# A change to a kernel

A Trainium2 kernel in Tile. Each change is traced through the code before it is run; then its result is given, and at the end why.

## The inputs

From the reference program:

~~~python
D_MODEL = 1024
BATCH = 1
SEQ = 128
DEPTH = 1
DEC_BATCH = 1
DEC_SEQ = 1024
PAST_LEN = 256
GRID_W = 64
MIX_W = D_MODEL
FOURIER_W = D_MODEL // 4
FOURIER_HEADS = 4
FOURIER_DH = FOURIER_W // FOURIER_HEADS
MLSTM_W = 3 * D_MODEL // 8
MLSTM_HEADS = 4
MLSTM_DH = MLSTM_W // MLSTM_HEADS
S5_W = MIX_W - FOURIER_W - MLSTM_W
S5_GROUP_CH = 16
S5_GROUPS = S5_W // S5_GROUP_CH
S5_STATE = 64
N_GATES = 2 * 2 * MLSTM_HEADS
P_IN = FOURIER_W + 3 * MLSTM_W + N_GATES + MLSTM_W + S5_W
D_FF = -(-8 * D_MODEL // (3 * 256)) * 256
CHUNK = 128
EPS = 1e-6
kernel_name = "hybrid_fnet_mlstm_s5_prefix_dit_step"
F32 = jnp.float32
~~~

The reference program's inputs, by name, type and shape:

~~~text
x_prompt: float32 [1, 128, 1024]
x_sample: float32 [1, 1024, 1024]
state_mlstm_C: float32 [1, 1, 2, 4, 96, 96]
state_mlstm_n: float32 [1, 1, 2, 4, 96]
state_mlstm_m: float32 [1, 1, 2, 4]
state_s5_re: float32 [1, 1, 2, 24, 64]
state_s5_im: float32 [1, 1, 2, 24, 64]
c: float32 [1, 1024]
c_ctx: float32 [1024]
w_ada: float32 [1, 1024, 6144]
b_ada: float32 [1, 6144]
norm1_w: float32 [1, 1024]
norm2_w: float32 [1, 1024]
w_in: float32 [1, 1024, 2192]
b_gates: float32 [1, 16]
w_fourier: float32 [1, 256, 256]
mlstm_norm_w: float32 [1, 384]
s5_lambda_re: float32 [1, 2, 24, 64]
s5_lambda_im: float32 [1, 2, 24, 64]
s5_log_step: float32 [1, 2, 24]
s5_b_re: float32 [1, 24, 64, 16]
s5_b_im: float32 [1, 24, 64, 16]
s5_c_re: float32 [1, 24, 16, 64]
s5_c_im: float32 [1, 24, 16, 64]
s5_d: float32 [1, 24, 16]
w_glu: float32 [1, 384, 768]
w_out: float32 [1, 1024, 1024]
w_gate: float32 [1, 1024, 2816]
w_up: float32 [1, 1024, 2816]
w_down: float32 [1, 2816, 1024]
norm_f: float32 [1024]
~~~

## The kernel

This version passes the check below. Parts that the changes do not touch are left out, as marked.

~~~python
from bisect import bisect_left
from collections import defaultdict
from contextlib import ExitStack
import numpy as np
import concourse.bass as bass
import concourse.tile as tile
from concourse import mybir
from concourse._compat import with_exitstack
F32 = mybir.dt.float32
F32R = mybir.dt.float32r
BF16 = mybir.dt.bfloat16
AF = mybir.ActivationFunctionType
# ... lines 13 to 16 left out
D = 1024
NT = 9
NTOK = 1152
NB = 3
BL = 384
H = 4
DH = 96
G = 24
HG = 2
NS = G // HG
NP = 146
# ... lines 28 to 74 left out
class Pool:
    def __init__(self, w, pool, bufs):
        self.w, self.pool, self.bufs, self.hist, self.kept = w, pool, bufs, defaultdict(list), {}
    def place(self, shape, dt, name, bufs=None):
        self.kept[name] = self.tile(shape, dt, name, bufs=bufs)
    def tile(self, shape, dt, name, tag=None, bufs=None):
        if (tag or name) in self.kept:
            return self.kept.pop(tag or name)
        n = self.bufs if bufs is None else bufs
        t = self.pool.tile(shape, dt, name=name, tag=tag or name, bufs=n)
        h = self.hist[tag or name]
        h.append(t.tensor.name)
        if len(h) > n:
            self.w.free[h[-1]] = self.w.last.get(h[-1 - n], 0.0)
        return t
class Weaver:
# ... lines 91 to 94 left out
        self.done, self.streams, self.order = set(), {}, {}
        self.banks, self.idle = banks, {i: 0.0 for i in range(8)}
        self.held, self.fed = {}, {}
# ... lines 98 to 105 left out
    def slot(self, busy, t, cost):
# ... lines 107 to 109 left out
        first, begin = i, min(t, busy[i][0]) if i < len(busy) else t
# ... lines 111 to 132 left out
    def has(self, *names):
        return lambda: all(n in self.done for n in names)
    def bank(self, *shapes, keep=0):
        yield lambda: len(self.idle) >= len(shapes) + keep
        out = []
        for sh in shapes:
            i = min(self.idle, key=self.idle.get)
            t = self.banks.tile(sh, F32, name=f"bank{i}", tag=f"bank{i}", bufs=1)
            self.free[t.tensor.name] = self.idle.pop(i)
            self.held[t.tensor.name] = i
            out.append(t)
        return out
    def give(self, *tiles):
        for t in tiles:
            n = t.tensor.name
            self.idle[self.held.pop(n)] = self.last.get(n, 0.0)
    def add(self, name, gen, prio):
        self.streams[name] = [gen, None]
        self.order[name] = prio
# ... lines 152 to 167 left out
    def run(self, *until):
        while not all(n in self.done for n in until):
            best = None
            for name in sorted(self.streams, key=self.order.get):
                h = self.head(name)
                if isinstance(h, Either):
                    h = [min(h, key=lambda s: self.start(s) + s.cost)]
                if h is not None:
                    t = self.start(h[0] if isinstance(h, list) else h)
                    if best is None or t < best[0] - 1.0:
                        best = (t, name, h)
            if best is None:
                if any(self.head(n) is not None for n in list(self.streams)) or all(n in self.done for n in until):
                    continue
                raise RuntimeError(f"streams are stuck: {list(self.streams)}")
            for s in best[2] if isinstance(best[2], list) else [best[2]]:
                self.emit(s)
            self.streams[best[1]][1] = None
@with_exitstack
def tile_trunk(ctx, tc, I, O, dbg=None):
# ... lines 188 to 190 left out
    V, S, P_, T, Q = (Engine(k, e) for k, e in zip("VSPTQ", (nc.vector, nc.scalar, nc.gpsimd, nc.tensor, nc.sync)))
    VP = object()
    wv = Weaver(ctx.enter_context(tc.tile_pool(name="pp", bufs=1, space=PSUM)))
    has, bank, give, add, run, done = wv.has, wv.bank, wv.give, wv.add, wv.run, wv.done
    def show(name, ap):
        if dbg is not None and name in dbg:
            t = nc.dram_tensor("dbg_" + name, tuple(ap.shape), F32, kind="ExternalOutput").ap()
            nc.sync.dma_start(t, ap if ap.dtype == F32 else ap.bitcast(F32))
    def pool(stack, name, bufs=1, side=None):
        return Pool(wv, stack.enter_context(tc.tile_pool(name=name, bufs=bufs, side=side, reuse_waits="tile")), bufs)
    const = pool(ctx, "const")
    small = pool(ctx, "small", 2)
    dram = ctx.enter_context(tc.tile_pool(name="dram", bufs=1, space=DRAM))
    def mm3(out, lh, ll, rh, rl, first, last, upon=False):
        return [T.matmul(out, lh, rl, start=first, stop=False, skip_group_check=upon),
                T.matmul(out, ll, rh, start=False, stop=False, skip_group_check=upon),
                T.matmul(out, lh, rh, start=False, stop=last, skip_group_check=upon)]
    def tt(e, out, a, b, op):
        if e is VP:
            return Either(tt(x, out, a, b, op) for x in (V, P_))
        return e.tensor_tensor(out=out, in0=a, in1=b, op=op)
# ... lines 212 to 216 left out
        return V.scalar_tensor_tensor(out=out, in0=a, scalar=s, in1=b, op0=op0, op1=op1)
    def act(out, a, f, **k):
        return S.activation(out=out, in_=a, func=f, **k)
# ... lines 220 to 222 left out
    def feed(name, items, make, depth):
        f = wv.fed[name] = [[], 0]
        def stream():
            for n, it in enumerate(items):
                yield lambda n=n: n - f[1] < (depth(n) if callable(depth) else depth)
                t = yield from make(it)
                f[0].append(t)
        return stream()
    def take(name):
        f = wv.fed[name]
        yield lambda: len(f[0]) > 0
        return f[0].pop(0)
    def used(name):
        wv.fed[name][1] += 1
# ... lines 237 to 240 left out
        yield lambda n=f[2]: n - f[1] < depth
# ... lines 242 to 251 left out
    def rstd_of(ss, n, width, tag, bufs=None):
# ... lines 253 to 263 left out
    def cst(name, shape, src=None, pl=const, eng=P_):
# ... lines 265 to 273 left out
        return dram.tile(shape, F32, name=n)
# ... lines 275 to 280 left out
    x1_d = scratch("x1_d", [NT, 128, D])
    nit_d = scratch("nit_d", [2, NT, H, 128])
    g_d = scratch("g_d", [2, 2, D])
# ... lines 284 to 303 left out
    AB = [const.tile([128, 4, 2, 2], F32, name=f"AB{i}") for i in range(4)]
    ADA = [(0, 2, 1, 3), (4, 5, 6, 8, 7, 9, 10, 11)]
    def ada_loads(part, raw_of, depth):
        def load(it):
            j, k0 = it
            raw = yield from raw_of()
# ... lines 310 to 361 left out
    def norm_turn(pl):
        cur = []
        def make(it):
            b, k = it
            if k == 0:
                cur[:] = yield from take("xs")
            ps, = yield from bank([128, BL], keep=1)
            yield [T.transpose(ps[:, i * 128:(i + 1) * 128], cur[i][:, k * 128:(k + 1) * 128], ident) for i in range(3)]
            if k == 7:
                for i in range(3):
                    used("x")
            if k % 4 == 0:
                yield has(f"affine0{k // 4}")
            t = pl.tile([128, BL], F32, name="xt", tag="xt", bufs=3)
            ab = AB[k // 4]
            for a, e, st in ([(0, BL, 0)] if b < 2 else [(0, 256, 0), (256, BL, 1)]):
                yield act(t[:, a:e], ps[:, a:e], AF.Identity, scale=ab[:, k % 4, 0, st:st + 1], bias=ab[:, k % 4, 1, st:st + 1])
            give(ps)
            return t
# ... lines 381 to 391 left out
    def load_x(t, c):
        return Q.dma_start(t, I["x_sample"][c * 128:(c + 1) * 128] if c < 8 else I["x_prompt"])
    def norm_first(pl):
        def make(c):
            yield has(("wa24", "wa12", "wa14")[c] if c < 3 else "adafeed")
            x = pl.tile([128, D], F32, name="x", tag="x", bufs=XS)
            yield load_x(x, c)
            return x
        add("xfeed", feed("x", range(NT), make, XS), 4)
        ss = pl.tile([128, NT], F32, name="ss")
        def scale(b):
            xt = []
            for i in range(3):
                x = yield from take("x")
                sq = pl.tile([128, D], BF16, name="sq", bufs=1)
# ... lines 407 to 450 left out
    def wfeed_make(n):
        yield has("wa32")
        raw = wp.tile([128, 8, 128], F32, name="wraw", bufs=2)
        yield Q.dma_start(raw, I["w_feat"][n])
        i = next(wturn) % 2
        hi = wp.tile([128, 8, 128], F32R, name=f"whi{i}")
        lo = wp.tile([128, 8, 128], F32R, name=f"wlo{i}")
        yield from split(raw, hi, lo, P_)
        return hi, lo
    def project(kinds, batch=1):
        tiles = [(kd, g) for kd in kinds for g in range(KINDS[kd][1])]
        for t0 in range(0, len(tiles), batch):
            cur = tiles[t0:t0 + batch]
            ws, sts = [], []
            for b in range(NB):
                yield has(f"x{b}")
                for n, (kd, g) in enumerate(cur):
                    if b == 0:
                        ws.append((yield from take("wfeat")))
                        sts.append(wp.tile([128, 8 * NP], F32, name="st", bufs=2))
                    hi, lo = ws[n]
# ... lines 472 to 477 left out
    def project_out(kinds):
        for _ in range(NB * sum(KINDS[kd][1] for kd in kinds)):
            kd, g, b, st, ps = yield from take("pev")
# ... lines 481 to 496 left out
    def s5_small(pl):
# ... lines 498 to 524 left out
        lr, li, st = sm("lr"), sm("li"), sm("stp")
# ... lines 526 to 534 left out
        yield act(lam8, x, AF.Exp, scale=8.0)
# ... lines 536 to 545 left out
        cs, sn = sm("cs"), sm("sn")
# ... lines 547 to 551 left out
        for i in range(4):
            pr, pi_, pn = sm(f"pwr{i}"), sm(f"pwi{i}"), sm(f"pwn{i}")
# ... lines 554 to 561 left out
        sq = [(cs, sn)]
# ... lines 563 to 577 left out
        yield V.reciprocal(out=den, in_=den)
# ... lines 579 to 626 left out
    def s5_out(pl):
        cw, dd = L5["cw"], L5["dd"]
        for s in range(NS):
# ... lines 630 to 638 left out
            wo = pl.tile([128, 2, HG, 128], F32, name="wo", bufs=2)
# ... lines 640 to 681 left out
    def s5_run(pl, par, x0, fin):
# ... lines 683 to 688 left out
        for pr in range(par, G // 2, 2):
# ... lines 690 to 696 left out
            pS = yield from bank([128, 2, NP], [128, 2, NP], keep=2)
# ... lines 698 to 738 left out
            wo, tm = L5["out", pr]
# ... lines 740 to 766 left out
    avec = ml.tile([128, 2, NT, H], F32, name="avec")
# ... lines 768 to 773 left out
    def vg_feed(pl):
        def make(k0):
            raw = pl.tile([128, 2, 400], F32, name="vraw", bufs=2)
            yield Q.dma_start(raw, I["w_vg"][:, k0:k0 + 2])
            hi = pl.tile([128, 2, 400], F32R, name=f"vhi{k0}")
            lo = pl.tile([128, 2, 400], F32R, name=f"vlo{k0}")
            yield from split(raw, hi, lo, VP)
            return hi, lo
        return feed("vg", range(0, 8, 2), make, 4)
    def vg_project(pl):
        ws = []
# ... lines 785 to 787 left out
        for c in range(NT):
# ... lines 789 to 791 left out
            for k in range(8):
                if c == 0 and k % 2 == 0:
                    ws.append((yield from take("vg")))
                hi, lo = ws[k // 2]
# ... lines 796 to 804 left out
    def mlstm_prep(mp_):
# ... lines 806 to 828 left out
        yield act(e, e, AF.Exp, scale=-1.0)
        yield act(e, e, AF.Ln, bias=1.0)
        yield tt(V, lf, lf, e, ALU.subtract)
        for t in range(2):
            src = [lf[:, :, d, :] if t == 0 else g4[:, :, d, 0, :] for d in range(2)]
# ... lines 834 to 849 left out
        yield V.tensor_tensor_scan(out=bS, data0=one, data1=L[:, 0], initial=0.0, op0=ALU.mult, op1=ALU.add)
        yield V.tensor_tensor_scan(out=mL, data0=L[:, 0], data1=L[:, 1], initial=-3.0e38, op0=ALU.add, op1=ALU.max)
# ... lines 852 to 866 left out
        yield act(it, nm, AF.Exp, bias=mpc)
        fl = L[:, 0]
        yield act(fl, mS, AF.Exp, scale=-1.0)
        for d in range(2):
            yield Q.dma_start(O[4][0, 0, d, :].unsqueeze(1), mS[32 + 64 * d:36 + 64 * d, 127:128])
        pn, = yield from bank([128, 2, 100], keep=1)
        for t, src in ((0, nm), (1, it)):
# ... lines 874 to 889 left out
        for t, (u, src) in enumerate(((mL, fl), (bS, it))):
# ... lines 891 to 907 left out
            return raws.tile([128, 1024], F32, name="fraw").rearrange("p (k j) -> p k j", k=2)
# ... lines 909 to 924 left out
    for n, shape, k in (("wo", [128, 2, HG, 128], 2), ("tm", [128, HG, 128], 2), ("R", [16, HG, 15, 16], 1), ("wi", [128, HG, 2, 128], 2),
                        ("bp0", [128, HG, 8, 16], 1), ("bp1", [128, HG, 8, 16], 1), ("fo", [128, 2, G], 1), ("cf0", [128, G], 1), ("cf1", [128, G], 1)):
# ... lines 927 to 937 left out
        return raws.tile([128, 1024], F32, name="fraw").rearrange("p (k j) -> p k j", k=2)
# ... lines 939 to 953 left out
    def glu_weights(gp, yp):
        def make(k):
            raw = yp.tile([128, 768], F32, name="wgr")
            yield Q.dma_start(raw, I["w_glu"][:, k])
            w = [gp.tile([128, 768], F32R, name=f"wg{i}{k}") for i in range(2)]
            yield from split(raw, w[0], w[1], P_)
            return w
        return feed("gluw", range(3), make, 3)
    def glu_load(gp):
        def make(k):
            yield has(*[f"y{p}" for p in range(4 * k, 4 * k + 4)])
            yT = gp.tile([128, 8, 144], F32, name="yT", bufs=2)
            yield Q.dma_start(yT, y_d[8 * k:8 * k + 8].rearrange("g c t n -> (g c) t n"))
            return yT
        return feed("yT", range(3), make, 2)
    def glu_feed(gp):
        def make(k):
            yT = yield from take("yT")
            yield has(f"xfree{k}")
            y = [unit("t", k, i, "y", (8, 144)) for i in range(2)]
            yield from split(yT, y[0], y[1], V)
            used("yT")
            return (yield from take("gluw")), y
        return feed("glu", range(3), make, 3)
    def glu(gp):
        wy = []
        for b in range(NB):
            ns = slice(48 * b, 48 * b + 48)
            for i in range(3):
                pg = yield from bank([128, 8, 48], [128, 8, 48])
                sg_ = gp.tile([128, 8, 48], F32, name="sgl", bufs=2)
                so = gp.tile([128, 48, 8], F32, name="so", bufs=2)
                for j in (1, 0):
                    cs = slice(384 * j + 128 * i, 384 * j + 128 * i + 128)
# ... lines 988 to 1008 left out
    def kv_feed(pl):
        def make(c):
            yield has("k0", "k1", "k2")
            kc = yield from load_heads(pl, k_d, c, "skc", 2)
            va = yield from load_va(pl, c, "sva", 2)
            return kc, va
        return feed("kc", order, make, 2)
    def kv_weight(pl):
        def make(c):
            kc, va = yield from take("kc")
            yield has("prep")
            pk, = yield from bank([128, H, 96], keep=2)
            yield [T.transpose(pk[:, h], kc[:, h], ident[:96, :96]) for h in range(H)]
            kt = pl.tile([128, H, 96], F32, name="kt", bufs=3)
            yield act(kt, pk, AF.Copy)
            give(pk)
            wvv = pl.tile([128, H, 2, 97], F32, name="wv", bufs=2)
            for d in range(2):
                yield tt(V if d else P_, wvv[:, :, d], va, wvec[:, d, c].unsqueeze(2).to_broadcast([128, H, 97]), ALU.mult)
            used("kc")
            return kt, wvv
        return feed("kw", order, make, 2)
    def mlstm_states(pl):
# ... lines 1032 to 1035 left out
        def decayed(d, c):
            dc = pl.tile([96, H, 97], F32, name="dc", bufs=2)
            g = gcol(d, c)
            yield tt(P_, dc, Cst[d][:, c], ends[:96, 1, g:g + 4].unsqueeze(2).to_broadcast([96, H, 97]), ALU.mult)
            return dc
        hp = [slice(0, 2), slice(2, 4)]
        for c in order:
            kt, wvv = yield from take("kw")
            pkv = yield from bank([96, 2, 2, 97], [96, 2, 2, 97], keep=1)
# ... lines 1045 to 1048 left out
            used("kw")
            if c == 8:
                for d in range(2):
# ... lines 1052 to 1054 left out
                    yield P_.dma_start(O[2][0, 0, d].rearrange("h k e -> k h e"), cn[:, :, 0:96])
                    yield P_.dma_start(O[3][0, 0, d].rearrange("h k -> k h"), cn[:, :, 96])
# ... lines 1057 to 1067 left out
    def fourier(fp):
        fc = {n: fp.tile([128, 128], F32, name=n) for n in ("cch", "sch", "crw", "srw", "nsrw", "ccl", "nscl", "cpr", "nspr")}
        wf = fp.tile([128, 2, 256], F32, name="wf")
        for n in ("cch", "sch"):
            yield Q.dma_start(fc[n], I[n])
        yield Q.dma_start(wf, I["w_four"])
        for n in ("crw", "srw", "nsrw", "ccl", "nscl", "cpr", "nspr"):
            yield Q.dma_start(fc[n], I[n])
        mcs = fp.tile([128, 2, 512], F32, name="mcs")
        for kt in range(2):
            pm, = yield from bank([128, 512], keep=1)
# ... lines 1079 to 1086 left out
        add("zfeed", feed("z", range(9), zload, 3), 20)
        def to_ab(_):
            z = yield from take("z")
            pa, = yield from bank([128, 512], keep=1)
            for kt in range(2):
                yield T.matmul(pa, z[:, kt], mcs[:, kt], start=kt == 0, stop=kt == 1)
            used("z")
# ... lines 1094 to 1097 left out
        add("ab", feed("ab", range(9), to_ab, 2), 29)
        for cl in range(8):
            ab = yield from take("ab")
            pv, = yield from bank([128, 512], keep=1)
# ... lines 1102 to 1105 left out
            used("ab")
# ... lines 1107 to 1117 left out
        yield has("vstore", "ab")
        add("vfeed", feed("v", range(8), vload, 4), 20)
        for b in range(NB):
            yield lambda b=b: len(MF) > b
            po = yield from bank([128, BL], [128, BL], keep=1)
            for i in range(3):
                c = 3 * b + i
                if c < 8:
                    t, cm, sm2 = (yield from take("v")), fc["ccl"], fc["nscl"]
                else:
                    t, cm, sm2 = (yield from take("ab")), fc["cpr"], fc["nspr"]
                for ft in range(2):
                    o = po[ft][:, i * 128:(i + 1) * 128]
                    yield [T.matmul(o, t[:, ft * 128:ft * 128 + 128], cm, start=True, stop=False),
                           T.matmul(o, t[:, 256 + ft * 128:256 + ft * 128 + 128], sm2, start=False, stop=True)]
                if c < 8:
                    used("v")
            for ft in range(2):
                yield from split(po[ft], MF[b][0][:, ft], MF[b][1][:, ft], V)
            give(*po)
            done.add(f"mf{b}")
    VS = 2
    def v_store(fp):
        wv.fed["pv"] = [[], 0]
        for _ in range(8):
            cl, pv = yield from take("pv")
# ... lines 1144 to 1147 left out
    MF = []
    sg = ctx.enter_context(ExitStack())
    gp = pool(sg, "glu")
    with ExitStack() as sy:
# ... lines 1152 to 1157 left out
        run("proj", "ada")
# ... lines 1159 to 1163 left out
        add("vstore", v_store(four), 28)
        add("fourier", fourier(four), 30)
        run("prep", "glufeed")
# ... lines 1167 to 1170 left out
    run("glu", "states")
    sg.close()
    MT = [[unit("t", b, i, "mt", (3, BL)) for i in range(2)] for b in range(NB)]
    front = []
    def mlstm_front(pl):
        nxt = {}
        def loads(c):
            nxt[c] = ((yield from load_heads(pl, q_d, c, "qc", 3)), (yield from load_heads(pl, k_d, c, "kc", 2)),
                      (yield from load_va(pl, c, "va", 3)))
        def nload(c, d):
            nb = pl.tile([128, H, 128], F32, name="nb", bufs=2)
            yield Q.dma_start(nb, nit_d[d, c if d == 0 or c == 8 else 7 - c].unsqueeze(0).to_broadcast([128, H, 128]))
            nxt[c, d] = nb
        yield from loads(0)
        yield from nload(0, 0)
        for c in range(NT):
            if c > 1:
                yield has(f"pn{c - 2}")
            if c + 1 < NT:
                yield from loads(c + 1)
            qc, kc, va = nxt.pop(c)
            out = []
            pS, = yield from bank([128, H, 128], keep=1)
            for h in range(H):
                yield T.matmul(pS[:, h], kc[:, h], qc[:, h], start=True, stop=True)
            for d in range(2):
                if d == 0:
                    yield from nload(c, 1)
# ... lines 1199 to 1210 stand in the diff
            add(f"back{c}", mlstm_back(pl, c), c)
    def mlstm_back(pl, c):
        b, i = divmod(c, 3)
        cs = slice(i * 128, (i + 1) * 128)
        if c > 1:
            yield has(f"m{c - 2}")
        og = pl.tile([128, 3, 128], F32, name="og", bufs=2)
        yield Q.dma_start(og, o_d[:, chunk_slice(c)].rearrange("(i p) t -> p i t", i=3))
        hs = []
        for d, (p, qc, va) in enumerate(front[c]):
            g = gcol(d, c)
            pn = yield from bank(*[[128, H, 97]] * (1 + (c < 8)), keep=1)
# ... lines 1223 to 1245 stand in the diff
            yield act(sq[:, h], hh[:, h], AF.Square, accum_out=s4[:, h:h + 1])
        rr = yield from rstd_of(s4, H, DH, f"r2{c % 2}")
        yield tt(V, hh, hh, rr.unsqueeze(2).to_broadcast([128, H, 96]), ALU.mult)
        pt, = yield from bank([128, 3, 128], keep=1)
        hf = hh.rearrange("p h e -> p (h e)")
        yield [T.transpose(pt[:, j], hf[:, j * 128:(j + 1) * 128], ident) for j in range(3)]
        mt = pl.tile([128, 3, 128], F32, name=f"mt{c % 2}")
        yield tt(V, mt, pt, og, ALU.mult)
        give(pt)
# ... lines 1255 to 1356 stand in the diff
        for i, c in enumerate(cs):
            yield ts(V, x1[c], x1[c], r[:, i:i + 1], ALU.mult)
    def affined(cs, k, t):
        ps, = yield from bank([128, len(cs), 128], keep=1)
        yield [T.transpose(ps[:, i], x1[c][:, k * 128:(k + 1) * 128], ident) for i, c in enumerate(cs)]
        yield has(f"affine1{k // 4}")
        ab, st = AB[2 + k // 4], int(cs[0] == 8)
        yield act(t, ps, AF.Identity, scale=ab[:, k % 4, 0, st:st + 1], bias=ab[:, k % 4, 1, st:st + 1])
        give(ps)
    def norm_h0():
        yield has(*[f"x1_{c}" for c in range(4)])
        yield from scaled(range(4))
        for k in range(8):
            if k % 4 == 0:
                yield has(f"ob{k // 4}")
                Y["12"[k // 4] + "1"] = [unit("f", k // 4, n, "y2", (4, 512)) for n in range(2)]
            t = xw.tile([128, 512], F32, name="xt", bufs=4)
            yield from affined(range(4), k, t)
            hi, lo = Y["12"[k // 4] + "1"]
            yield from split(t, hi[:, k % 4], lo[:, k % 4], V)
        for _ in range(4):
            used("x1")
    def norm_h1():
# ... lines 1380 to 1385 left out
        def unit_of(i, name):
            yield has(f"wo{i}")
            return wo_unit(i, name).rearrange("p (k t) -> p k t", k=4)
        def new(q, *at):
            us = []
            for n, i in enumerate(at):
                us.append((yield from unit_of(i, f"{q}{n}")))
# ... lines 1393 to 1395 left out
        for k in KS:
            b12.append(xw.tile([128, 512], F32, name="xt", bufs=4))
# ... lines 1398 to 1406 left out
        for k in KS:
            yield from affined(range(4, 8), k + 4, b22[:, k])
            if k == 0:
                yield has("obf")
                Y["22"] = [unit("f", 2, n, "y2", (4, 512)) for n in range(2)]
            yield from split(b22[:, k], *[u[:, k] for u in Y["22"]], VP)
        for _ in range(4):
            used("x1")
# ... lines 1415 to 1426 left out
        yield from new("T4", 7, 2)
        for k in KS:
            d, e = (xw.tile([128, 512], F32, name=n, bufs=b) for n, b in (("xd", 2), ("xt", 4)))
            yield tt(VP, d, f("21", k)[0], f("T2", k)[0], ALU.subtract)
            yield tt(VP, e, f("21", k)[1], f("T2", k)[1], ALU.subtract)
            yield tt(VP, d, d, e, ALU.add)
            yield from split(d, *part["T4"][k], VP)
        done.add("T4")
    def norm_p():
        yield has("x1_8", "norm_h0")
        yield from scaled([8])
        YP.extend(unit("t", 0, n, "yp", (8, 128)) for n in range(2))
        for k0 in range(0, 8, 2):
            t = xw.tile([128, 2, 128], F32, name="xtp")
            for k in range(2):
# ... lines 1442 to 1448 stand in the diff
    h_d = [scratch(f"h_d{g}", [7, b - a, 128, 512]) for g, (a, b) in enumerate(GROUPS)]
    hp_d = [scratch(f"hp_d{g}", [3, b - a, 128, 128]) for g, (a, b) in enumerate(GROUPS)]
    for n in ("r0", "r1", "S"):
        wv.fed[n] = [[], 0, 0]
    def weights1():
        def cut(h, raw):
            yield from room(f"r{h}", 1)
            yield has(f"ob{1 + h}")
            rs = [unit("t", 1 + h, n, "r", (4, 2, 128)) for n in range(2)]
            yield from split(raw, *rs, VP)
            push(f"r{h}", rs)
        def fraw():
            t = yield from take("fraw")
            return t.rearrange("p (k d j) -> p k d j", k=4, d=2)
        def part(h):
            raw = yield from fraw()
            yield from cut(h, raw)
            return raw
        def psplit(src):
            yield from room("S", 2)
            s = [fa.tile([128, 4, 128], F32R, name=f"s{n}", bufs=2) for n in "hl"]
            yield from split(src, *s, VP)
            push("S", s)
        for n in range(2 * NG):
            w0 = yield from part(0)
            if n < 2:
                used("fraw")
                w1 = yield from part(1)
                used("fraw")
                continue
            w1 = yield from fraw()
# ... lines 1480 to 1487 left out
            used("fraw")
            yield tt(VP, w1[:, :, 0], w1[:, :, 0], d, ALU.subtract)
            yield from psplit(w1[:, :, 0])
            used("fraw")
    def prod(ps, w, q):
        for k in range(4):
            yield mm3(ps, w[0][:, k], w[1][:, k], Y[q][0][:, k], Y[q][1][:, k], k == 0, k == 3)
    def prompt(bp, h, r):
        yield has("norm_p")
        for k in range(4):
            yield mm3(bp, YP[0][:, 4 * h + k], YP[1][:, 4 * h + k], r[0][:, k], r[1][:, k], h == 0 and k == 0, h == 1 and k == 3)
    def prompt_out(i, up, bp, pg, pl):
        hp = pl.tile([128, 2, 128], F32, name=f"hp{up}")
        if not up:
            yield act(hp, bp, AF.Silu)
            pg.append(hp)
# ... lines 1504 to 1507 left out
    def prompt_store(i, hp, pl):
# ... lines 1509 to 1514 left out
        q = P_ if i == NG - 1 else Q
# ... lines 1516 to 1519 left out
    def gate_up():
# ... lines 1521 to 1523 left out
        for i in range(1, NG):
# ... lines 1525 to 1527 left out
    def first_unit():
        gate, val, pg = {}, {}, []
        for up in range(2):
            r0 = yield from take("r0")
            ab = []
            for d in range(2):
# ... lines 1534 to 1537 left out
                if up:
                    t = xw.tile([128, D], F32, name="xr", bufs=5)
                    ab.append((t[:, 0:512], t[:, 512:1024]))
                else:
                    ab.append([L5["fpu"].tile([128, 512], F32, name="pu", bufs=4) for _ in range(2)])
# ... lines 1543 to 1560 left out
            r1 = yield from take("r1")
# ... lines 1562 to 1564 left out
            bp, = yield from bank([128, 2, 128], keep=1)
            yield from prompt(bp, 0, r0)
            used("r0")
# ... lines 1568 to 1570 left out
            used("r1")
            hp = yield from prompt_out(0, up, bp, pg, L5["fpu"])
        pend.append((0, hp, L5["fpu"]))
# ... lines 1574 to 1578 left out
        yield from put("P1", val[0])
# ... lines 1580 to 1584 left out
    def gate_or_up(i, up, sg, pg):
        r = [(yield from take("r0")), None]
        g, n, _ = where[i]
        if up and i == NG - 1:
# ... lines 1589 to 1591 left out
        def spart(ps, q):
            s = yield from take("S")
            yield from prod(ps, s, q)
            used("S")
        def fresh(name, bufs):
            return L5["ffb"].tile([128, 512], F32, name=name, bufs=bufs)
        def store(m, t):
            yield (P_ if i == NG - 1 else Q).dma_start(h_d[g][MS.index(m), n], t)
        def hsum(m, a, b, op, out=None):
            t = L5["ffb"].tile([128, 512], F32, name="hs", bufs=3) if out is None else out
# ... lines 1602 to 1604 left out
        def hidden(q):
            if q != 1:
                yield from store({3: "P4", 0: "P1", 2: "P2"}[q], sg[q])
# ... lines 1608 to 1612 left out
        def result(q, src):
            if not up:
                sg[q] = fresh("sg", 5)
                yield act(sg[q], src, AF.Silu)
            else:
                yield tt(VP, sg[q], src, sg[q], ALU.mult)
# ... lines 1619 to 1624 left out
        if pend:
            yield from prompt_store(*pend.pop())
        bp, = yield from bank([128, 2, 128], keep=1)
        yield from prompt(bp, 0, r[0])
        used("r0")
# ... lines 1630 to 1646 left out
        bc, = yield from bank([128, 512], keep=1)
        r[1] = yield from take("r1")
# ... lines 1649 to 1657 left out
        used("r1")
# ... lines 1659 to 1666 left out
        if up:
            pend.append((i, hp, L5["ffb"]))
            if i == NG - 1:
                yield from prompt_store(*pend.pop())
    def down_start():
        yield has("last_up")
        raw = [L5["ffb"].tile([128, 512], F32, name=f"{n}raw") for n in "hw"]
        yield Q.dma_start(raw[0], h_d[0][0, 0])
        yield Q.dma_start(raw[1], I["w_down"][1, 0, :, 0:512])
        hs, ws = [[L5["ffb"].tile([128, 512], F32R, name=f"{n}{x}") for x in "hl"] for n in "hw"]
        yield from split(raw[0], *hs, VP)
        yield from split(raw[1], *ws, VP)
        early = []
        yield has("gate_up")
        for t in range(4):
            early.extend((yield from bank([128, 512], keep=1)))
            yield mm3(early[t], *[x[:, chunk_slice(t)] for x in hs], *ws, True, False)
        L5["early"] = early
# ... lines 1685 to 1691 stand in the diff
        run("fourier")
# ... lines 1693 to 1699 stand in the diff
    fa = pool(so_, "ffa", side="right")
    done.add("woB")
    xst, xsa = ctx.enter_context(ExitStack()), ctx.enter_context(ExitStack())
    xw = pool(xst, "xw")
    xa = pool(xsa, "xa")
    ss2 = xw.tile([128, NT], F32, name="ss2")
    add("x1evac", evac_x1(), 9)
    add("x1feed", x1_feed(xw), 19)
    add("norm_h0", norm_h0(), 10)
    add("norm_h1", norm_h1(), 11)
    add("norm_p", norm_p(), 12)
    run("woutfeed")
    add("weights1", weights1(), 21)
    add("gate_up", gate_up(), 50)
    run("out", "x1evac")
    xsa.close()
    L5["fpu"] = pool(so_, "fpu", side="right")
    done.add("fpu")
    run("norm_h1", "norm_p", "unit0")
# ... lines 1719 to 1722 left out
    run("gate_up", "down_start")
# ... lines 1724 to 1730 left out
    acc = [acc_p.tile([128, D], F32, name=f"acc{c}") for c in range(NT)]
    fin_ = pool(dst, "fin")
    nf = fin_.tile([128, D], F32, name="nf")
    g2bc, g2p = (fin_.tile([128, D], F32, name=n) for n in ("g2bc", "g2p"))
    sqd = fin_.tile([128, 512], BF16, name="sqd")
    cols = [slice(0, 512), slice(512, 1024)]
# ... lines 1737 to 1741 left out
    SIZE = [b - a for a, b in GROUPS]
    STEPS = [(m, g) for m in MS for g in range(NGR)]
    PROMPT = {"P2": 1, "P1": 0, "P3": 2, "P7": 0}
    turn = defaultdict(int)
    def ring(name, n, shape, dt=F32):
        i = turn[name] % n
        turn[name] += 1
        return fd.tile(shape, dt, name=f"{name}{i}", bufs=1)
    def hraw_feed():
        def make(it):
            m, g = it
            if it == STEPS[1]:
                yield has("wp0")
            t = ring("hr", 3, [128, 3, 512])[:, 0:SIZE[g]]
            yield Q.dma_start(t, h_d[g][MS.index(m)].rearrange("i p t -> p i t"))
            return t
        return feed("hr", STEPS, make, 3)
    def hp_feed():
        def make(it):
            m, g = it
            yield has("wp1")
            t = ring("hpr", 2, [128, 3, 128])[:, 0:SIZE[g]]
            yield Q.dma_start(t, hp_d[g][PROMPT[m]].rearrange("i p t -> p i t"))
            return t
        return feed("hpr", [it for it in STEPS if it[0] in PROMPT], make, 2)
    def cut3(r, hs, parts=(slice(None),), eng_lo=VP):
        for i in parts:
            yield from split(r[:, i], *[x[:, i] for x in hs], eng_lo)
    def h_ops():
        for m, g in STEPS:
            r = yield from take("hr")
            yield from room("oh", OHS)
            t = ring("oh", OHS, [128, 2, 3, 512], F32R)
            hs = [t[:, x, 0:SIZE[g]] for x in range(2)]
            yield from (cut3(r, hs, (1, 2), V) if (m, g) == STEPS[0] else cut3(r, hs))
            used("hr")
            push("oh", hs)
            done.add(f"oh{turn['oh'] - 1}")
    def hp_ops():
        for m, g in STEPS:
            if m in PROMPT:
                if (m, g) == STEPS[0]:
                    yield has("ow1", "oh1")
                r = yield from take("hpr")
                yield from room("hp", 2)
                t = ring("hp", 2, [128, 2, 3, 128], F32R)
                hs = [t[:, x, 0:SIZE[g]] for x in range(2)]
                yield from split(r, *hs, VP)
                used("hpr")
                push("hp", hs)
    KEEP = {"12": "kt", "22": "k22"}
    LOADS = [(m, q, g) for m, qs in (("P2", ("21",)), ("P5", ("12", "11")), ("P3", ("22",)), ("P1", ("11",)), ("P7", ("12",)), ("P4", ("21",)))
             for g in range(NGR) for q in qs]
    KT, K22 = {}, {}
    def w_feed():
        count = iter(range(len(LOADS)))
        def make(it):
            m, q, g = it
            a, b = GROUPS[g]
            if (m, q) in (("P5", "12"), ("P3", "22")):
                t = fd.tile([128, SIZE[g], 512], F32, name=f"{KEEP[q]}{g}")
            else:
                t = ring("wp", WPS, [128, 3, 512])[:, 0:SIZE[g]]
            yield Q.dma_start(t, I["w_down"][int(q[0]) - 1, a:b, :, cols[int(q[1]) - 1]].rearrange("i p d -> p i d"))
            done.add(f"wp{next(count)}")
            return t
        return feed("wp", LOADS, make, lambda n: WPS + KEPT[n])
    KEPT = [sum((m, q) in (("P5", "12"), ("P3", "22")) for m, q, g in LOADS[:n]) for n in range(len(LOADS))]
    def w_ops():
        for m, g in STEPS:
            kept = False
            if m == "P5":
                KT[g] = yield from take("wp")
            w = KT[g] if m == "P6" else (yield from take("wp"))
            if m == "P5":
                yield tt(VP, KT[g], KT[g], w, ALU.subtract)
                used("wp")
                w, kept = KT[g], True
            elif m == "P3":
                K22[g], kept = w, True
            elif m == "P6":
                yield tt(VP, w, K22[g], w, ALU.subtract)
                kept = True
            elif m == "P7":
                yield tt(VP, w, w, K22[g], ALU.subtract)
            elif m == "P4":
# ... lines 1828 to 1830 left out
            ws = [t[:, x, 0:SIZE[g]] for x in range(2)]
            yield from (cut3(w, ws, (1, 2, 0), V) if (m, g) == STEPS[0] else cut3(w, ws))
            if not kept:
                used("wp")
            push("ow", ws)
            done.add(f"ow{turn['ow'] - 1}")
    BEGIN = {"P2", "P5", "P1"}
    END = {"P2", "P3", "P4"}
    def down():
        pp = {}
        ps = list(L5["early"])
        for m in MS:
            held = []
            def row(t, hs, ws, i, first, last):
                if first:
                    ps[t], = yield from bank([128, 512])
                yield mm3(ps[t], hs[0][:, i, chunk_slice(t)], hs[1][:, i, chunk_slice(t)], ws[0][:, i], ws[1][:, i], first, last, m not in BEGIN)
                if last:
                    push("out", (m, t, ps[t]))
            for g in range(NGR):
                ws = yield from take("ow")
                hs = yield from take("oh")
                if m == MS[-1] and g >= NGR - 2:
                    held.append((g, hs, ws))
                    continue
                for i in range(SIZE[g]):
                    if (m, g, i) != (MS[0], 0, 0):
                        for t in range(4):
                            yield from row(t, hs, ws, i, m in BEGIN and g == i == 0, (g, i) == (NGR - 1, SIZE[-1] - 1))
                if m in PROMPT:
                    j, first = (0, m == "P2") if m in ("P2", "P1") else (1, m == "P3")
# ... lines 1862 to 1899 left out
    def xfeed():
        def make(n):
            yield lambda: n < len(PLACES)
            c, j = PLACES[n]
            x = fin_.tile([128, 512], F32, name="xf", bufs=4)
            yield Q.dma_start(x, x1_d[c][:, cols[j]])
            return x
# ... lines 1907 to 1937 left out
        for cs in [slice(0, D)] if c != 7 else cols:
# ... lines 1939 to 2024 left out
def build(inputs, dbg=None):
    import concourse.bacc as bacc
    nc = bacc.Bacc("TRN2", target_bir_lowering=False, num_devices=1)
    arrays, I = {}, {}
    for name, a in layouts(inputs).items():
        arrays[f"in_{name}_dram"] = a
        I[name] = nc.dram_tensor(f"in_{name}_dram", a.shape, mybir.dt.from_np(a.dtype), kind="ExternalInput").ap()
# ... lines 2032 to 2042 left out
~~~

## The check

Each version is built for the chip and then run in the instruction-level simulator with its race detector on. The run must end, and the outputs must be finite and agree with the reference within bounds. A version can fail by a data race, a semaphore race, a deadlock, NaN or inf, wrong values, a read of memory that it has not written, or a refusal by the build. The simulator fills memory that was never written with NaN and refuses most reads of bytes that still belong to an earlier tile. Tile gives a tile its slot at its first write; tiles of one tag take their slots in the order in which the code first writes them, while other ready work may be reordered; a deadlock over slots is found when the kernel is built.

## Change 1, to the kernel above

~~~diff
--- before.py
+++ after.py
@@ -1199,12 +1199,11 @@
                 elif c + 1 < NT:
                     yield from nload(c + 1, 0)
                 nb = nxt.pop((c, d))
-                e = pl.tile([128, H, 128], F32, name="eD", bufs=2)
+                p = pl.tile([128, H, 128], F32, name=f"P{d}", bufs=2)
                 yield tt(VP, nb, nb, masks[d].unsqueeze(1).to_broadcast([128, H, 128]), ALU.add)
                 for h in range(H):
-                    yield act(e[:, h], nb[:, h], AF.Exp, bias=avec[:, d, c, h:h + 1])
-                p = pl.tile([128, H, 128], F32, name=f"P{d}", bufs=2)
-                yield tt(V, p, e, pS, ALU.mult)
+                    yield act(p[:, h], nb[:, h], AF.Exp, bias=avec[:, d, c, h:h + 1])
+                yield tt(V, p, p, pS, ALU.mult)
                 out.append((p, qc, va))
             give(pS)
             front.append(out)
@@ -1223,23 +1222,22 @@
             for h in range(H):
                 yield [T.matmul(pn[0][:, h], p[:, h], va[:, h], start=True, stop=True)] + ([
                        T.matmul(pn[1][:, h], qc[:, h], Cst[d][:, c, h], start=True, stop=True)] if c < 8 else [])
-            nu = pn[0]
+            nu, so = pl.tile([128, H, 97], F32, name=f"nu{d}"), pn[0]
             if c < 8:
-                nu = pl.tile([128, H, 97], F32, name=f"nu{d}")
                 yield tt(V, nu, pn[1], flr[:, 1, g:g + 4].unsqueeze(2).to_broadcast([128, H, 97]), ALU.mult)
                 yield tt(V, nu, nu, pn[0], ALU.add)
                 give(*pn)
+                so = nu
             r = pl.tile([128, H], F32, name=f"r{c % 2}", bufs=2)
-            yield act(r, nu[:, :, 96], AF.Abs)
+            yield act(r, so[:, :, 96], AF.Abs)
             yield tt(V, r, r, flr[:, 0, g:g + 4], ALU.max)
             yield V.reciprocal(out=r, in_=r)
-            hh = pl.tile([128, H, 96], F32, name=f"h{d}", bufs=2)
-            yield tt(V, hh, nu[:, :, 0:96], r.unsqueeze(2).to_broadcast([128, H, 96]), ALU.mult)
+            yield tt(V, nu[:, :, 0:96], so[:, :, 0:96], r.unsqueeze(2).to_broadcast([128, H, 96]), ALU.mult)
             if c == 8:
                 give(*pn)
-            hs.append(hh)
+            hs.append(nu[:, :, 0:96])
         done.add(f"pn{c}")
-        hh, sq = hs
+        hh, sq = pl.tile([128, H, 96], F32, name="h", bufs=2), hs[0]
         yield tt(VP, hh, hs[0], hs[1], ALU.add)
         s4 = pl.tile([128, H], F32, name=f"s4{c % 2}")
         for h in range(H):
@@ -1255,102 +1253,114 @@
         yield from split(mt, MT[b][0][:, :, cs], MT[b][1][:, :, cs], VP)
         done.add(f"m{c}")
     x1, x1_banks = {}, {}
+    ssh = const.tile([128, 2, NT], F32, name="ssh")
     Y, YP, R2 = {}, [], {}
     def raw_feed():
         yield has("araw1")
         def make(src):
             raw = raws.tile([128, 1024], F32, name="fraw")
-            yield Q.dma_start(raw, src)
+            yield Q.dma_start(raw.rearrange("p (k c) -> p k c", k=2) if len(src.shape) == 3 else raw, src)
             return raw
-        yield from feed("fraw", [I["w_out"][k] for k in range(8)] + [I[n][i, h].rearrange("p k d j -> p (k d j)") for i in range(NG)
+        yield from feed("fraw", [I["w_out"][2 * k:2 * k + 2, :, 512 * j:512 * j + 512].rearrange("k p c -> p k c") for j in range(2) for k in range(4)] + [I[n][i, h].rearrange("p k d j -> p (k d j)") for i in range(NG)
                     for n in ("w_gate", "w_up") for h in range(2)], make, RAWS)
     def wout_feed():
-        def make(k):
+        def make(u):
             raw = yield from take("fraw")
-            if k >= WOA:
-                yield has("woB" if k > WOM else "woM")
-            t = wo_unit(k, f"wo{k}")
+            if u >= WOA:
+                yield has("woB" if u > WOM else "woM")
+            t = wo_unit(u, f"wo{u}")
             hi, lo = t[:, 0:D], t[:, D:2 * D]
             yield from split(raw, hi, lo, VP)
             used("fraw")
-            return hi, lo
+            return [x.rearrange("p (k c) -> p k c", k=2) for x in (hi, lo)]
         return feed("wout", range(8), make, 8)
     def wo_unit(k, name):
         p = L5["woA" if k < WOA else "woB" if k > WOM else "woM"]
         return p.tile([128, 2 * D], F32R, name=name, tag=f"wo{k}")
+    def out_project():
+        for j in range(2):
+            ws, po = [], {}
+            def mm(c, ks):
+                b, i = divmod(c, 3)
+                cs = slice(i * 128, (i + 1) * 128)
+                for k in ks:
+                    if len(ws) <= k // 2:
+                        ws.append((yield from take("wout")))
+                    m = [(MF[b][n][:, (k + 2) % 5] if k < 5 else MT[b][n][:, k - 5])[:, cs] for n in range(2)]
+                    w = [x[:, k % 2] for x in ws[k // 2]]
+                    yield mm3(po[c], *m, *w, k == 0, k == 7)
+                    if c == 8 and k % 2:
+                        done.add(f"wo{4 * j + k // 2}")
+                    if j and c == 8 and k == 4:
+                        done.add("obf")
+            def begin(c):
+                yield lambda c=c: len(MF) > c // 3
+                po[c], = yield from bank([128, 512], keep=0 if j else 2)
+                yield from mm(c, range(3))
+                yield has(f"mf{c // 3}")
+                yield from mm(c, range(3, 5))
+            if j == 0:
+                yield has("vstore")
+                yield from begin(0)
+            for c in range(NT):
+                if j:
+                    yield from begin(c)
+                elif c + 1 < NT:
+                    yield from begin(c + 1)
+                yield has(f"m{c}")
+                yield from mm(c, range(5, 8))
+                x1_banks[c, j] = po.pop(c)
+                if j and c % 3 == 2:
+                    done.add(f"ob{c // 3}")
+        done.add("out")
+    def halved(c, j):
+        js = slice(512 * j, 512 * j + 512)
+        return I["x_sample"][c * 128:(c + 1) * 128, js] if c < 8 else I["x_prompt"][:, js]
+    def gated(pl, c, j, x, g1):
+        yield lambda: (c, j) in x1_banks
+        po = x1_banks[c, j]
+        t = pl.tile([128, 512], F32, name="gt", bufs=2)
+        yield tt(V, t, po, g1, ALU.mult)
+        give(po)
+        yield tt(VP, x, x, t, ALU.add)
+        sq = pl.tile([128, 512], F32, name="gt", bufs=2)
+        yield act(sq[:, 0:256].bitcast(BF16), x, AF.Square, accum_out=ssh[:, j, c:c + 1])
+    def gate_row(pl, c, j):
+        g1 = pl.tile([128, 512], F32, name="g1")
+        yield Q.dma_start(g1, g_d[0, c // 8:c // 8 + 1, 512 * j:512 * j + 512].to_broadcast([128, 512]))
+        return g1
+    def xh_feed(pl):
+        def make(c):
+            x = pl.tile([128, 512], F32, name="xh", bufs=3)
+            yield Q.dma_start(x, halved(c, 0))
+            return x
+        return feed("xh", range(NT), make, 3)
+    def evac_x0(pl):
+        for c in range(NT):
+            if c in (0, 8):
+                g1 = yield from gate_row(pl, c, 0)
+            x = yield from take("xh")
+            yield from gated(pl, c, 0, x, g1)
+            yield Q.dma_start(x1_d[c][:, 0:512], x)
+            used("xh")
+            done.add(f"x0_{c}")
     def x1_feed(xw):
         def make(c):
             x = xw.tile([128, D], F32, name="xr", bufs=5)
-            yield load_x(x, c)
+            yield has(f"x0_{c}")
+            yield Q.dma_start(x[:, 512:], halved(c, 1))
+            yield Q.dma_start(x[:, 0:512], x1_d[c][:, 0:512])
             return x
         return feed("x1", range(NT), make, 5)
-    def out_project():
-        ws = []
-        def mm(b, i, k, po):
-            cs = slice(i * 128, (i + 1) * 128)
-            m = [(MF[b][n][:, (k + 2) % 5] if k < 5 else MT[b][n][:, k - 5])[:, cs] for n in range(2)]
-            st = []
-            for f, (lh, rh) in enumerate(((m[0], ws[k][1]), (m[1], ws[k][0]), (m[0], ws[k][0]))):
-                for j in range(2):
-                    st.append(T.matmul(po[j], lh, rh[:, j * 512:(j + 1) * 512], start=k == 0 and f == 0, stop=k == 7 and f == 2))
-            return st
-        for b in range(NB):
-            if b == 0:
-                pos = []
-                yield has("vstore")
-                for i in range(2):
-                    pos.append((yield from bank([128, 512], [128, 512], keep=2)))
-                for k in range(5):
-                    ws.append((yield from take("wout")))
-                    if k == 3:
-                        yield has("mf0")
-                    for i in range(2):
-                        yield mm(b, i, k, pos[i])
-                for k in range(5, 8):
-                    ws.append((yield from take("wout")))
-                    for i in range(2):
-                        if k == 5:
-                            yield has(f"m{i}")
-                        yield mm(b, i, k, pos[i])
-                pos.append((yield from bank([128, 512], [128, 512])))
-                yield has("m2")
-                for k in range(8):
-                    yield mm(b, 2, k, pos[2])
-                for i in range(3):
-                    x1_banks[i] = pos[i]
-            else:
-                for i in range(3):
-                    po = yield from bank([128, 512], [128, 512])
-                    for k in range(8):
-                        if k == 3:
-                            yield has(f"mf{b}")
-                        if k == 5:
-                            yield has(f"m{3 * b + i}")
-                        yield mm(b, i, k, po)
-                        if b == 2 and i == 2:
-                            done.add(f"wo{k}")
-                            if k == 4:
-                                done.add("obf")
-                    x1_banks[3 * b + i] = po
-            done.add(f"ob{b}")
     def evac_x1():
         for c in range(NT):
             if c in (0, 8):
-                g1 = xa.tile([128, D], F32, name="g1")
-                yield Q.dma_start(g1, g_d[0, c // 8:c // 8 + 1].to_broadcast([128, D]))
+                g1 = yield from gate_row(xa, c, 1)
             x = yield from take("x1")
             x1[c] = x
-            yield lambda c=c: c in x1_banks
-            po = x1_banks[c]
-            for j in range(2):
-                js = slice(j * 512, (j + 1) * 512)
-                t = xa.tile([128, 512], F32, name="gt", bufs=2)
-                yield tt(V, t, po[j], g1[:, js], ALU.mult)
-                yield tt(P_, x[:, js], x[:, js], t, ALU.add)
-            give(*po)
-            yield Q.dma_start(x1_d[c], x)
-            sq = xa.tile([128, 512], F32, name="gt", bufs=2)
-            yield act(sq.bitcast(BF16), x, AF.Square, accum_out=ss2[:, c:c + 1])
+            yield from gated(xa, c, 1, x[:, 512:], g1)
+            yield Q.dma_start(x1_d[c][:, 512:], x[:, 512:])
+            yield tt(V, ss2[:, c:c + 1], ssh[:, 0, c:c + 1], ssh[:, 1, c:c + 1], ALU.add)
             done.add(f"x1_{c}")
     def scaled(cs):
         r = yield from rstd_of(ss2[:, cs[0]:cs[-1] + 1], len(cs), D, f"r1{len(cs)}")
@@ -1442,7 +1452,7 @@
                 yield from affined([8], k0 + k, t[:, k:k + 1])
             yield from split(t, *[y[:, k0:k0 + 2] for y in YP], VP)
     NG = NFF // 2
-    WOA, WOM = 2, 4
+    WOA, WOM = 2, 3
     GROUPS = [(0, 3), (3, 6), (6, 9), (9, 11)]
     MS = ("P2", "P5", "P3", "P1", "P6", "P7", "P4")
     where = {i: (g, i - a, b - a) for g, (a, b) in enumerate(GROUPS) for i in range(a, b)}
@@ -1685,7 +1695,14 @@
     fsb = ctx.enter_context(ExitStack())
     with ExitStack() as sm_:
         mw = pool(sm_, "mw")
+        for n, shape, k in (("mt0", [128, 3, 128], 1), ("mt1", [128, 3, 128], 1), ("og", [128, 3, 128], 2), ("nu0", [128, H, 97], 1),
+                            ("nu1", [128, H, 97], 1), ("h", [128, H, 96], 2), ("xh", [128, 512], 3), ("gt", [128, 512], 2), ("g1", [128, 512], 1),
+                            ("va", [128, H, 97], 3), ("qc", [96, H, 128], 3), ("kc", [96, H, 128], 2), ("nb", [128, H, 128], 2),
+                            ("P0", [128, H, 128], 2), ("P1", [128, H, 128], 2)):
+            mw.place(shape, F32, n, k)
         add("front", mlstm_front(mw), 0)
+        add("xhfeed", xh_feed(mw), 19)
+        add("x0evac", evac_x0(mw), 9)
         add("fraw", raw_feed(), 24)
         add("woutfeed", wout_feed(), 25)
         add("out", out_project(), 40)
@@ -1693,7 +1710,7 @@
         sf_.close()
         L5["woM"] = pool(so_, "woM", side="right")
         done.add("woM")
-        run("front", *[f"m{c}" for c in range(NT)])
+        run("front", "x0evac")
     mst.close()
     mlst.close()
     L5["woB"] = pool(so_, "woB", side="right")
~~~

### Trace

1. The diff, in order.
- `mlstm_front`: tag `eD` goes. `P{d}` takes the Exp result and is multiplied in place by PSUM `pS`.
- `mlstm_back`: `nu{d}` (one slot) now holds the normalised heads. One tag `h` (two slots) replaces `h0`/`h1`.
- New `ssh` [128,2,9]. `raw_feed` and `wout_feed` cut `w_out` by column half and row pair.
- `out_project` runs half j=0 over nine chunks, then j=1, one bank per chunk.
- New `xh_feed`, `evac_x0`, `gated`, `gate_row`. `x1_feed` reloads the left half from `x1_d`.
- `WOM` goes from 4 to 3, fifteen tags are placed in `mw`, and the run ends on `x0evac`.

2. Front. ScalarE writes `p[:, h]` for h = 0..3, which covers all 512 columns. Then `tt(V, p, p, pS, ALU.mult)` has one SBUF and one PSUM input and equal in-and-out addresses. The slot of `P0` at chunk 2 is that of chunk 0, whose readers were emitted before `pn0`. The front waits for `pn{c - 2}` first. Closed.

3. Back, c < 8. `nu` gets pn[1]·flr, then + pn[0]. `Abs` reads column 96, and columns 0:96 are scaled in place. At c = 8, `so = pn[0]`: only columns 0:96 of `nu` are written, and column 96 is read from `so`, which is PSUM. No unwritten byte of `nu` is read. `give(*pn)` comes after the last read of `so`.

4. `hh, sq = pl.tile(... name="h"), hs[0]`: hh reads both `nu` tiles, then the squares overwrite `hs[0]` in [128,96] pieces. This is a write after read that Tile orders. The sum reads `hs[0]` before the squares, so the values hold.

5. Could the longer life of one-slot `nu0` make a cycle? `nu0` of chunk c+1 waits for the squares of chunk c, which need `nu1` of c, which needs the banks of (c, d=1). A cycle forms if chunk c+1 writes `nu0` and gives its bank before chunk c takes its d=1 bank, and that same bank is taken. Back c+1 begins only after `has(f"m{c - 1}")` and after its front. The front needs `pn{c-1}` and has two sets of loads and eight Exps to pass. Back c needs only `m{c-2}`, and for c < 7 both need three idle banks, with c first in priority.

6. The odd trip is chunk 8: it needs one bank plus keep 1, while chunk 7 needs two plus 1. Chunk 8 still waits for `m6` and for a front that begins at `pn6`. Chunk 7 could start at `m5`. A squeeze to exactly two idle banks would be needed: j=0 holds po[c] and po[c+1], evacuation one more, the front one, which leaves four. The three for chunk 7 are there. The later `pt` bank cannot close a cycle, since the squares of c do not depend on `pt`. The emission order rests partly on the left-out `start`/`head` lines. Nothing printed produces the cycle.

7. Weights. Unit u = 4j + kk loads `w_out[2kk:2kk+2, :, 512j:...]` into raw viewed as [128,2,512], 4 KiB per partition on both sides. The hidden halves are viewed the same way. For k=5, j=1: `ws[2]` is u=6, index 1, so row block 5, right half. The `MF` index (k+2)%5 is unchanged. k=0,1,2 use 2,3,4, and k=3,4 use 0,1 after `mf{c//3}`. `w_gate`/`w_up` sources have two dims and take the plain branch. Correct.

8. Products. `mm3` gives hi·lo, lo·hi, hi·hi with start at k=0's first and stop at k=7's last. Each po is a full 2 KiB bank held by one group, so the start rule of the Trainium skill's PSUM page (a first matmul clears the bits of its whole bank) hits no neighbour. The open groups for c and c+1 lie in different banks.

9. Units and waits. u0, u1 are in woA; u2, u3 wait for `woM`; u4..u7 wait for `woB`. `begin(0)` stops at k=4 for u2. It holds one bank while `fourier` runs to its end, after which `woM` is added. j=1 stops at k=0 for u4 holding one bank. `x0evac` needs only j=0 banks, so the run ends and `woB` opens. No circle.

10. Release names. `wo0`..`wo3` are marked at c=8 of j=0. u0 and u1 have their last reader there. u2 is marked at k=5, after chunk 7's k=5..7, because `begin(8)` precedes those and covers only k 0..4. `ob{b}` and `obf` are marked only in j=1, after the last reads of MT and MF. `norm_h0` reuses MF only after `ob`. Closed.

11. Bank budget in j=1. x1 has five slots, so chunks 0..4 evacuate. `norm_h0` frees four after `ob1`. Chunks 5..8 can hold four banks and `gate_up` one, which leaves three, and `affined` asks for two. It proceeds.

12. Evacuation. `xh` has three slots, feed depth 3, `used("xh")` after the square and the store. `gt` has two slots: t is written, read, then sq. `sq[:, 0:256].bitcast(BF16)` is 512 bf16, matching x. `t` reads PSUM on V. The VP add has both operands in SBUF, legal for GpSimd, which the skill bars from PSUM.

13. DRAM. The store `x1_d[c][:, 0:512]` and its later load are both DMAs, and the skill says one queue does not order two DMAs. `x1_d` is a tile of the `dram` pool, so Tile records the read after write and waits for completion. `x0_{c}` also puts the load after it in the code. Left and right halves are both written before `xfeed` reads them.

14. `ssh` columns: j=0 from `evac_x0`, j=1 from `evac_x1`, then added into `ss2`. All nine are written before `rstd_of`. `g1` has one slot. The chunk 8 row comes after all chunk 7 uses are emitted.

15. Placed tags: each `place` is popped by the first `tile` of that name, with equal slots and with shapes that match the printed uses (`load_heads` and `load_va` are left out). Growth in `mw`: +12288 for xh, gt, g1; −4096 for eD; −3072 for h, so +5120 bytes. woM loses 8192 bytes when it stands beside mw. woB gains that after mw closes. The total cannot be formed from the printed lines.

16. Weighing: no certain fault. The riskiest new access is the reload of `x1_d[c][:, 0:512]`, closed by the tracked DRAM tile and `has(f"x0_{c}")`. The residual risks are the one-slot `nu0` with the banks and the space while the fourier pool is open. The forecast is a pass.

Verdict before the run: it passes the check (chance of passing: 69 in 100).

### Result

The version deadlocked.

~~~text
DeadlockException: Deadlock detected!
Tile nu0_5210 (needed by I-5212, InstTensorTensor from kernel.py::120) is waiting for a slot of tag 'nu0' (without tag= or offset=, a tile's tag is its name) of pool 'mw' (bufs=1); all of that tag's slots are held by nu0_5035.
Tile nb_5283 (needed by I-5284, InstDMACopy from kernel.py::120) is waiting for a slot of tag 'nb' (without tag= or offset=, a tile's tag is its name) of pool 'mw' (bufs=2); all of that tag's slots are held by nb_5172, nb_5235.
If the tiles on a line above must be live at the same time, raise bufs= for their tag or give some of them another tag.
  line 2055, in kernel: nc, arrays = build(inputs)
  line 2050, in build: with tile.TileContext(nc) as tc:
~~~

## Trying a fix

Step 5 asked about this cycle but dismissed it. `nu0_5210`'s first write, tensor-tensor I-5212, needs the only `nu0` slot, held by the preceding chunk's `nu0_5035`. Before the change `nu0` ended with its d=0 scaling. `hs.append(nu[:, :, 0:96])` and `sq = hs[0]` keep it through d=1, the sum and four squares. The next back waits only for `m{c - 2}`, so its write can be placed before those uses; work behind it then withholds the release. Whether that passes through an engine's order or a reused bank is not shown; no bank is named. `nb_5283`, with both slots held by `nb_5172` and `nb_5235`, is likely a consequence. Repair: place the squares before the next back's banks; a second slot would cost 1568 bytes. `nu1`, `h`, `P{d}`, `gt` need no further wait.

~~~diff
--- before.py
+++ after.py
@@ -1217,4 +1217,6 @@
         yield Q.dma_start(og, o_d[:, chunk_slice(c)].rearrange("(i p) t -> p i t", i=3))
         hs = []
+        if c:
+            yield has(f"hsq{c - 1}")
         for d, (p, qc, va) in enumerate(front[c]):
             g = gcol(d, c)
@@ -1243,4 +1245,5 @@
         for h in range(H):
             yield act(sq[:, h], hh[:, h], AF.Square, accum_out=s4[:, h:h + 1])
+        done.add(f"hsq{c}")
         rr = yield from rstd_of(s4, H, DH, f"r2{c % 2}")
         yield tt(V, hh, hh, rr.unsqueeze(2).to_broadcast([128, H, 96]), ALU.mult)
~~~

Every access to a chunk's `nu0` and `nu1` is now emitted before the next chunk takes a bank or writes either tile, so the one-slot order cannot turn back on itself. The new wait points only to an earlier chunk and holds no bank. It adds no bytes. What remains is a second fault behind the deadlock, such as a changed emission order elsewhere. A pass is likelier than not. Chance of passing: 77 in 100.

The patched version passed the check.

The pass confirms that emitting the squares before the next d loop removes the deadlock; the patched version was not run on a chip. It shows neither the ring's path nor that `nb` was a consequence. Which order `run` chose rests on the left-out lines of `start` and `head`. The patch cures the fault and keeps the change, but it also holds back the emission of the next back's d=0 matmuls, which do not write `nu0`. The forecast's "before the next chunk takes a bank" is false: `mlstm_front` takes one for `pS` without that wait.

## Why change 1 failed

The rule comes from the section on the check: a tile gets its slot at its first write, and tiles of one tag are first written in the order of the code. A one-slot tag therefore needs all uses of the old tile to be placed so that none depends on the new tile's write.

Before the change, `yield tt(V, hh, nu[:, :, 0:96], ...)` was the last read of `nu`, inside the turn of its own d. With that short life the version before the change passed without any wait between neighbouring backs.

On a chip. The build stops while the instructions are being ordered, so no program exists and nothing reaches a chip.

The trace in hindsight. Step 5 asked the right question and closed it wrongly. It relied on "both need three idle banks, with c first in priority" and on the pacing of the front. Neither holds back c+1 until the squares of c are emitted. `run` picks the earliest start, `if best is None or t < best[0] - 1.0`; among ready steps priority decides only near ties. The front of c+1 waits for `pn{c-1}`, not for `pn{c}`, so it can be finished while back c is still in its d loop.

The test was to list what back c still emits after its first `nu0` use (d=1 banks, `nu1`, sum, squares) and look for a `has` that holds back c+1 until then. The failing version prints none; the patched version has one.

Step 6's "Nothing printed produces the cycle" was no proof: no printed wait excluded the order that makes it. Its count of free banks does not help either, because a bank counts as idle once `give` is called, though its reader may be stuck on a slot. Step 16 listed the one-slot `nu0` as a residual risk and still forecast a pass. Step 14's "All nine are written before `rstd_of`" is false as written, though it had no part in the failure: `norm_h0` waits only for `x1_0` to `x1_3`, and its `scaled(range(4))` reads only those four columns.

To carry over. When a change lengthens the life of a one-slot tile in a generator that is interleaved with its successor, look for an explicit wait that puts the emission of the last use, read or write, before the successor's first write, or show that no use left after that write depends on it. With n slots, at least one of the n tiles that hold them must have no use left that depends on the new tile's write. Start-time picks, priorities and idle-bank counts show neither.
